# A change to a kernel

A Trainium2 kernel in raw Bass. Each change is traced through the code before it is run; then its result is given, and at the end why.

## The inputs

From the reference program:

~~~python
D_MODEL = 1024
BATCH = 1
SEQ = 256
DEPTH = 2
GRID_W = 64
CTX_LEN = 256
N_EVEN = (DEPTH + 1) // 2
N_ODD = DEPTH // 2
N_MOD = 6
FNET_GROUPS = 4
FNET_GROUP_DIM = 128
FNET_WIDTH = FNET_GROUPS * FNET_GROUP_DIM
NA_HEADS = 8
NA_HEAD_DIM = 64
NA_WIDTH = NA_HEADS * NA_HEAD_DIM
NA_KH_MAX = 8
NA_KW = 16
EVEN_IN_WIDTH = FNET_WIDTH + 3 * NA_WIDTH
EVEN_MIX_WIDTH = FNET_WIDTH + NA_WIDTH
GQA_Q_HEADS = 12
GQA_KV_HEADS = 3
GQA_HEAD_DIM = 64
GQA_Q_WIDTH = GQA_Q_HEADS * GQA_HEAD_DIM
GQA_KV_WIDTH = GQA_KV_HEADS * GQA_HEAD_DIM
Q_BLOCK = 128
ROPE_THETA = 10000.0
S5_GROUPS = 16
S5_GROUP_DIM = 16
S5_WIDTH = S5_GROUPS * S5_GROUP_DIM
S5_STATE = 64
S5_DT_MIN = 0.001
S5_DT_MAX = 0.1
ODD_IN_WIDTH = GQA_Q_WIDTH + 2 * GQA_KV_WIDTH + S5_WIDTH
ODD_MIX_WIDTH = GQA_Q_WIDTH + S5_WIDTH
D_FF_DENSE = 2816
N_EXPERTS = 8
TOP_K = 2
D_FF_EXPERT = 3584
EPS = 1e-6
NEG_INF = -1e30
kernel_name = 'hybrid_fourier_natten_gqa_s5_moe_dit'
~~~

The reference program's inputs, by name, type and shape:

~~~text
x: float32 [1, 256, 1024]
c: float32 [1, 1024]
ctx: float32 [1, 256, 1024]
c_ctx: float32 [1024]
ev_mod_w: float32 [1, 1024, 6144]
ev_mod_b: float32 [1, 6144]
ev_norm_mix: float32 [1, 1024]
ev_norm_ffn: float32 [1, 1024]
ev_w_in: float32 [1, 1024, 2048]
ev_q_gain: float32 [1, 64]
ev_k_gain: float32 [1, 64]
ev_rpb: float32 [1, 8, 15, 31]
ev_w_out: float32 [1, 1024, 1024]
ev_ffn_w1: float32 [1, 1024, 2816]
ev_ffn_w3: float32 [1, 1024, 2816]
ev_ffn_w2: float32 [1, 2816, 1024]
od_mod_w: float32 [1, 1024, 6144]
od_mod_b: float32 [1, 6144]
od_norm_mix: float32 [1, 1024]
od_norm_ffn: float32 [1, 1024]
od_w_in: float32 [1, 1024, 1408]
od_q_gain: float32 [1, 64]
od_k_gain: float32 [1, 64]
od_s5_a_re: float32 [1, 2, 16, 64]
od_s5_a_im: float32 [1, 2, 16, 64]
od_s5_log_step: float32 [1, 2, 16]
od_s5_b_re: float32 [1, 2, 16, 64, 16]
od_s5_b_im: float32 [1, 2, 16, 64, 16]
od_s5_c_re: float32 [1, 2, 16, 16, 64]
od_s5_c_im: float32 [1, 2, 16, 16, 64]
od_s5_d: float32 [1, 256]
od_s5_glu_w: float32 [1, 256, 256]
od_s5_glu_b: float32 [1, 256]
od_w_out: float32 [1, 1024, 1024]
od_router_w: float32 [1, 1024, 8]
od_router_b: float32 [1, 8]
od_exp_w1: float32 [1, 8, 1024, 3584]
od_exp_w3: float32 [1, 8, 1024, 3584]
od_exp_w2: float32 [1, 8, 3584, 1024]
~~~

## The kernel

This version passes the check below. Parts that the changes do not touch are left out, as marked.

~~~python
from contextlib import ExitStack
import numpy as np
import concourse.bass as bass
from concourse import mybir
F32 = mybir.dt.float32
F32R = mybir.dt.float32r
I32 = mybir.dt.int32
ALU = mybir.AluOpType
ACT = mybir.ActivationFunctionType
AX = mybir.AxisListType.X
P = 128
D = 1024
DC = D // P
# ... lines 14 to 17 left out
HD = 64
NA_HEADS, NA_KW, NA_DR = 8, 16, 15
ROWS = SEQ // GRID_W
QH, KVH = 12, 3
S5_GROUPS, S5_DIM, S5_STATE = 16, 16, 64
PAIRS = S5_GROUPS // 2
UNITS = 2 * PAIRS
# ... lines 25 to 28 left out
EPS = 1e-6
RPB_PAD = 127
RING, HALVES, HALF = 3, 6, 2048
# ... lines 32 to 39 stand in the diff
GATHER_AT = 8
E_UNITS = 2 * (W13_SLOTS + W2_SLOTS)
AHEAD = 3
F_UNITS = 2 * (UP_SLOTS + DOWN_SLOTS)
PASSES = ((0, 0), (0, 1), (1, 0))
RES_FFN = 8 * len(FG)
C_ID, C_REV, C_TRI, C_ONE, C_IOTA, C_MASK, C_COS, C_SIN = 0, 128, 256, 384, 512, 640, 704, 832
C_ALL = 960
V_COND, V_NORM, V_MODB, V_ARE, V_AIM, V_STEP, V_D, V_GLUB = 0, 16, 48, 144, 160, 176, 192, 194
V_HEAD, V_RB = 196, 452
V_RW = 460
V_ALL = 524
H_EQ, H_EK, H_OQ, H_OK = range(4)
M_SH1, M_SC1, M_G1, M_SH2, M_SC2, M_G2 = range(0, 48, 8)
S_R, S_PW = 21, 22
# ... lines 55 to 57 left out
def constants():
# ... lines 59 to 68 left out
    freq = 10000.0 ** (-np.arange(HD // 4, dtype=np.float32) / np.float32(HD // 4))
# ... lines 70 to 85 left out
def build(nc, a, out, stop=99):
    ctx = ExitStack()
    with ctx:
        def sb(name, shape, dt=F32):
            return ctx.enter_context(nc.sbuf_tensor(name, shape, dt))
        def sem(name):
            return ctx.enter_context(nc.semaphore(name))
        bank = [ctx.enter_context(nc.psum_tensor(f"bank{i}", [P, 512], F32)) for i in range(8)]
# ... lines 94 to 99 left out
        X = sb("X", [P, TILES, D])
        with ExitStack() as mixing:
            def mix(name, shape, dt=F32):
                return mixing.enter_context(nc.sbuf_tensor(name, shape, dt))
            S = mix("S", [P, 6656])
            HT = mix("HT", [P, 4096])
            B = mix("B", [P, FC * TOK])
        with ExitStack() as dense:
# ... lines 108 to 113 left out
            with nc.sbuf_tensor("gTr", [P, 2, max(FG), TOK], F32R) as gTr:
# ... lines 115 to 126 left out
        vec = sb("vec", [P, V_ALL])
        silc = sb("silc", [P, DC, 2])
        mod = [sb(f"mod{i}", [P, 48, 2]) for i in range(2)]
# ... lines 130 to 132 left out
        hss = sb("hss", [P, QH])
# ... lines 134 to 136 left out
        ident = cst[:, C_ID:C_ID + P]
        rev = cst[:, C_REV:C_REV + P]
        hT = HT[:, :].rearrange("p (c t) -> p c t", c=DC)
        xn = B[:, 0:TILES * D].rearrange("p (t d) -> p t d", t=TILES)
# ... lines 141 to 147 stand in the diff
        T1 = S[:, 4096:5120].rearrange("p (b n) -> p b n", b=2)
        dft = S[:, 5120:6400]
        bias = S[:, 0:1024].rearrange("p (b n) -> p b n", b=2)
        bias_raw = B[:, 8192:9216].rearrange("p (b n) -> p b n", b=2)
        prob = S[:, 1024:2560].rearrange("p (b n) -> p b n", b=3)
        pT = S[:, 2560:4608].rearrange("p (b k q) -> p b k q", b=2, k=4)
        s5v = sb("s5v", [P, 32, UNITS])
# ... lines 155 to 162 left out
        C5 = [B[:, 9984 + 512 * i:10496 + 512 * i].rearrange("p (u n) -> p u n", u=UNITS) for i in range(2)]
        gluw = B[:, 1536:2048].rearrange("p (k n) -> p k n", k=2)
# ... lines 165 to 181 stand in the diff
        gTall = B[:, 4352:6400].rearrange("p (e t) -> p e t", e=NE)
        gpick = B[:, 6400:8448].rearrange("p (t e s) -> p t e s", t=2, e=NE)
# ... lines 184 to 187 left out
        half_landed = [sem(f"half{i}_landed") for i in range(HALVES)]
        split_hi, split_lo, unit_done = sem("split_hi"), sem("split_lo"), sem("unit_done")
# ... lines 190 to 197 stand in the diff
            sem("in_psum"), sem("in_copied"), sem("in_squared"), sem("in_summed"), sem("in_normed"), sem("head_ready"))
        qk_turned, qk_act, qk_dve = sem("qk_turned"), sem("qk_act"), sem("qk_dve")
        four_a, four_t, four_b, four_o = sem("four_a"), sem("four_t"), sem("four_b"), sem("four_o")
        bias_landed = [sem("bias0_landed"), sem("bias1_landed")]
        bias_ready, bias_used = sem("bias_ready"), sem("bias_used")
        scores, row_max, exp_done, prob_ready, prob_turned, pt_ready, o_psum, o_ready = (
            sem("scores"), sem("row_max"), sem("exp_done"), sem("prob_ready"), sem("prob_turned"),
            sem("pt_ready"), sem("o_psum"), sem("o_ready"))
        gate_psum, gate_ready = sem("gate_psum"), sem("gate_ready")
        res_psum, res_gated, res_done = sem("res_psum"), sem("res_gated"), sem("res_done")
        up_silu, g_full, g_hi, g_lo = sem("up_silu"), sem("g_full"), sem("g_hi"), sem("g_lo")
        ht_hi, ht_lo = sem("ht_hi"), sem("ht_lo")
        mean_ready, root_ready = sem("mean_ready"), sem("root_ready")
        s5_rden, s5_raw, s5_c, s5_bbar, s5_turned, s5_bt_act, s5_bt_dve = (
            sem("s5_rden"), sem("s5_raw"), sem("s5_c"), sem("s5_bbar"), sem("s5_turned"),
            sem("s5_bt_act"), sem("s5_bt_dve"))
        s5_small, s5_table, s5_bu, s5_bu_used, s5_s, s5_y = (
            sem("s5_small"), sem("s5_table"), sem("s5_bu"), sem("s5_bu_used"), sem("s5_s"), sem("s5_y"))
        y5_ready, y5_gelu, glu_landed, glu_psum, glu_sig, ssm_ready = (
            sem("y5_ready"), sem("y5_gelu"), sem("glu_landed"), sem("glu_psum"), sem("glu_sig"), sem("ssm_ready"))
        logits, top_gap, top_exp, sel_ready, ranks, flag_ready = (
            sem("logits"), sem("top_gap"), sem("top_exp"), sem("sel_ready"), sem("ranks"), sem("flag_ready"))
        pick_ready, gpick_turned, gta_act, gta_dve = (
            sem("pick_ready"), sem("gpick_turned"), sem("gta_act"), sem("gta_dve"))
        e_gather, xf_act, xf_dve, xe_hi, xe_lo, e_silu, e_gated, e_turned, heT_hi, heT_lo = (
            sem("e_gather"), sem("xf_act"), sem("xf_dve"), sem("xe_hi"), sem("xe_lo"), sem("e_silu"),
            sem("e_gated"), sem("e_turned"), sem("heT_hi"), sem("heT_lo"))
        y_act, y_dve, e_scatter, e_added, gte_ready = (
            sem("y_act"), sem("y_dve"), sem("e_scatter"), sem("e_added"), sem("gte_ready"))
        final_ready, halves_reused = sem("final_ready"), sem("halves_reused")
        out_done = sem("out_done")
        block = ctx.enter_context(nc.Block())
        def part(i, h, n=HALF):
            return (WR if i == 0 else rest)[:, h % HALVES, 0:n]
        def slot(i):
            return ring[:, 2 * (i % RING):2 * (i % RING) + 2, :].rearrange("p h n -> p (h n)")
# ... lines 234 to 247 stand in the diff
            if i < S_OUT_E:
# ... lines 249 to 258 stand in the diff
        IN_COLS = [(0, 512), (512, 256), (768, 384), (1152, 256)]
        IN_JOBS = [(n, t) for n in range(4) for t in range(LAT_TILES if n < 2 else TILES)]
        ATTN_E = 4 * NA_HEADS
        def unit_width(g):
            what = F_ORDER[g]
            return HALF if what[0] == "up" else FG[what[1]] // 2 * 512
        NORMS = [(0, M_SH1, M_SC1, 4, 0), (0, M_SH2, M_SC2, 4, 8),
                 (1, M_SH1, M_SC1, 4, 8 + RES_FFN), (1, M_SH2, M_SC2, 2, 12 + RES_FFN)]
        def XN(q):
            return xnf if q == 1 else xn
        GATES = [(0, M_G1, 2), (0, M_G2, 2), (1, M_G1, 1), (1, M_G2, 1)]
        qT, kT = hT[:, 0:4], hT[:, 4:8]
        def even_jobs():
            jobs = []
            for h in range(NA_HEADS):
                rows = slice(64 * (h % 2), 64 * (h % 2) + HD)
                for t in range(2):
                    jobs.append((qT[rows, h // 2, t * P:(t + 1) * P], kT[rows, h // 2, :], TOK,
                                 [hn[:, 3, k, h * HD:(h + 1) * HD] for k in range(4)], h % 2, h, 0))
            for h in range(NA_HEADS):
                rows = slice(64 * (h % 2), 64 * (h % 2) + HD)
                for t in range(2, 4):
                    jobs.append((qT[rows, h // 2, t * P:(t + 1) * P], kT[rows, h // 2, SEQ:], CTX,
                                 [hn[:, 3, 2 + k, h * HD:(h + 1) * HD] for k in range(2)], h % 2, h, 1))
            return jobs
        EVEN_JOBS = even_jobs()
        ODD_JOBS = [(qTo[64 * (h % 2):64 * (h % 2) + HD, h // 2, t * P:(t + 1) * P],
                     kTo[64 * (h % 2):64 * (h % 2) + HD, h // 4, :], TOK,
                     [vn[:, k, (h // 4) * HD:(h // 4 + 1) * HD] for k in range(4)], h % 2, h, 0)
# ... lines 288 to 290 left out
        def _(sp):
            def load(i, parts):
                if i >= RING:
                    sp.wait_ge(*read(i - RING))
                for k, (dst, src) in enumerate(parts):
                    sp.dma_start(dst, src).then_inc(half_landed[(2 * i + k // 2) % HALVES], 16)
            def columns(i, w, lo, n):
                dst = slot(i)[:, 0:DC * n].rearrange("p (k n) -> p k n", k=DC)
                src = w.rearrange("(k p) n -> p k n", p=P)[:, :, lo:lo + n]
                load(i, [(dst[:, k:k + 2], src[:, k:k + 2]) for k in range(0, DC, 2)])
            def up_slot(i, n):
                dst = slot(i).rearrange("p (m k n) -> p m k n", m=2, k=DC)
# ... lines 303 to 305 left out
            def down_slot(i, q, d):
                k0, ks = sum(FG[:q]), FG[q] // 2
                dst = ring[:, 2 * (i % RING):2 * (i % RING) + 2, 0:ks * 512].rearrange("p h (k n) -> p h k n", k=ks)
                src = a["ev_ffn_w2"][0].rearrange("(k p) n -> p k n", p=P)[:, :, 512 * d:512 * d + 512]
# ... lines 310 to 316 stand in the diff
                columns(S_OUT_E + n, a["ev_w_out"][0], 512 * n, 512)
# ... lines 318 to 326 stand in the diff
                columns(S_OUT_O + n, a["od_w_out"][0], 512 * n, 512)
            if stop <= 14:
                return
            def expert_half(e, n, u, wait):
                h = (2 * S_MOE + u) % HALVES
                if wait:
                    sp.wait_ge(unit_done, F_UNITS + E_UNITS * n + u - HALVES + 1)
                    sp.sem_inc(halves_reused, 1)
                if u < 2 * W13_SLOTS:
                    m, k = divmod(u, 2)
                    dst = ring[:, h, :].rearrange("p (k m n) -> p k m n", k=4, m=2)
                    for i, w in enumerate((a["od_exp_w1"], a["od_exp_w3"])):
# ... lines 339 to 341 left out
                else:
                    r0 = 2 * P * (u - 2 * W13_SLOTS)
                    for i in range(2):
                        sp.dma_start(ring[:, h, i * D:(i + 1) * D],
                                     a["od_exp_w2"][0, bass.ds(e, 1), r0 + i * P:r0 + (i + 1) * P, :]
                                     .rearrange("o p n -> p (o n)")).then_inc(half_landed[h], 16)
            def expert_weights(rnd):
                for u in range(HALVES):
# ... lines 350 to 352 left out
                with sp.Fori(0, NE - 1) as e:
                    for u in range(HALVES, E_UNITS):
                        expert_half(e, e + NE * rnd, u, True)
                    for u in range(HALVES):
                        expert_half(e + 1, e + 1 + NE * rnd, u, True)
                for u in range(HALVES, E_UNITS):
# ... lines 359 to 365 left out
                sp.wait_ge(final_ready, 2 * (t + 1))
                sp.dma_start(out[0, t * P:(t + 1) * P, :], X[:, t, :]).then_inc(out_done, 16)
# ... lines 368 to 398 stand in the diff
                for c in range(DC):
                    k = DC * q + c
                    if k >= 2:
                        pe.wait_ge(ht_act if k % 2 == 0 else ht_dve, k // 2)
                    for t in range(tiles):
                        mm = pe.transpose(bank[k % 2][:, t * P:(t + 1) * P], XN(q)[:, t, c * P:(c + 1) * P], ident)
# ... lines 405 to 408 left out
            def w_in_even():
                wait_ht(0)
                for j in range(16):
# ... lines 412 to 419 left out
                    w = slot(S_IN_E + n).rearrange("p (k n) -> p k n", k=DC)
# ... lines 421 to 477 left out
            def pe_pv(jobs, r, i):
# ... lines 479 to 483 left out
                for k in range(keys // P):
                    mm = pe.matmul(bank[5 + h % 2][64 * half:64 * half + HD, 0:SEQ], vs[k], pT[:, h % 2, k, :],
                                   start=(k == 0), stop=(k == keys // P - 1))
                mm.then_inc(o_psum, 1)
            def gate_rows(q):
                layer, m, streams = GATES[q]
                k = 2 * sum(GATES[i][2] for i in range(q))
                for s in range(streams):
                    for half in range(2):
# ... lines 493 to 496 left out
                        for j in range(4):
                            c = m + 4 * half + j
                            mm = pe.matmul(bank[7][:, j * P:(j + 1) * P],
                                           mod[layer][:, c, s:s + 1].to_broadcast([P, P]), ident,
# ... lines 501 to 503 left out
            def w_out(slot0, tiles, oTv, r0):
                for half in range(2):
                    wait_slot(pe, slot0 + half)
                    w = slot(slot0 + half).rearrange("p (k n) -> p k n", k=DC)
                    for t in range(tiles):
                        r = r0 + half * tiles + t
                        if half * tiles + t >= 4:
                            pe.wait_ge(res_gated, r - 3)
                        for c in range(DC):
                            mm = pe.matmul(bank[3 + (half * tiles + t) % 4][:, :], oTv[:, c, t * P:(t + 1) * P],
                                           w[:, c, :], start=(c == 0), stop=(c == DC - 1))
                        mm.then_inc(res_psum, 1)
# ... lines 516 to 525 stand in the diff
                            q = F_ORDER[u - 1][1]
                            pe.wait_ge(res_gated, r0 + 8 * (q + 1))
                        for f in range(2):
                            for c in range(DC):
                                for x, (i, j) in enumerate(PASSES):
                                    mm = pe.matmul(bank[2 * m + f][:, :], w[i][:, c, f * P:(f + 1) * P],
                                                   hTr[:, j, c, :], start=(c == 0 and x == 0),
                                                   stop=(c == DC - 1 and x == 2))
# ... lines 534 to 541 stand in the diff
                                pe.wait_ge(g_full, k0 + FG[q])
                        for k in range(ks):
                            c = ks * kh + k
                            if d == 0:
                                pe.wait_ge(g_lo, k0 + c + 1)
                            for t in range(TILES):
                                for x, (i, j) in enumerate(PASSES):
                                    mm = pe.matmul(bank[t + (4 if d == 0 else 0)][:, :],
# ... lines 550 to 556 stand in the diff
            w_in_even()
            qk_turn_even()
            if stop <= 3:
# ... lines 560 to 577 left out
            def w_in_odd():
                wait_ht(2)
                for i, (n, t) in enumerate(IN_JOBS):
                    if t == 0:
                        wait_slot(pe, S_IN_O + n)
                    if i >= 4:
                        pe.wait_ge(*((in_normed, i + 5) if i - 4 < 8 else (in_copied, i + 1)))
                    w_ = IN_COLS[n][1]
                    w = slot(S_IN_O + n)[:, 0:DC * w_].rearrange("p (k n) -> p k n", k=DC)
# ... lines 587 to 612 left out
            def s5():
                pe.wait_ge(s5_bbar, 1)
                pe.wait_ge(in_normed, 16)
                for i in range(2):
                    for g in range(4):
                        mm = pe.transpose(bank[2 + i][:, g * P:(g + 1) * P],
                                          b_bar[i][:, 4 * g:4 * g + 4, :].rearrange("p u n -> p (u n)"), ident)
                    mm.then_inc(s5_turned, 1)
# ... lines 621 to 625 left out
                for k in range(UNITS + 1):
                    if k < UNITS:
# ... lines 628 to 646 left out
                for m in range(2):
                    for k in range(2):
# ... lines 649 to 655 stand in the diff
            if stop <= 10:
                return
# ... lines 658 to 666 left out
            w_out(S_OUT_O, 2, oTo, 8 + RES_FFN)
# ... lines 668 to 672 left out
            for t in range(2):
                for c in range(DC):
                    mm = pe.matmul(bank[2][:, 8 * t:8 * t + 8], hT[:, c, t * P:(t + 1) * P],
                                   vec[:, V_RW + 8 * c:V_RW + 8 * c + 8], start=(c == 0), stop=(c == DC - 1))
# ... lines 677 to 680 left out
            for o, parts in ((0, [(tri, 0)]), (8, [(one, 0), (tri, 1)]), (16, [(one, 0), (one, 1)])):
                for k, (m, t) in enumerate(parts):
# ... lines 683 to 701 left out
            def expert(e, rnd):
# ... lines 703 to 705 left out
                for u in range(E_UNITS):
                    pe.wait_ge(split_lo, g + u + 1)
                    w = [part(i, 2 * S_MOE + u) for i in range(2)]
                    if u < 2 * W13_SLOTS:
                        m, kh = divmod(u, 2)
# ... lines 711 to 718 left out
                        mm.then_inc(unit_done, 1)
                        if kh == 1 and m >= 1:
                            turn_hidden(n, m - 1)
                    else:
# ... lines 723 to 731 left out
                        mm.then_inc(unit_done, 1)
# ... lines 733 to 768 left out
        def _(act):
            act.dma_start(vec[:, :], a["vec"]).then_inc(vec_landed, 16)
            act.dma_start(cst[:, :], a["cst"]).then_inc(cst_landed, 16)
# ... lines 772 to 775 left out
            act.activation(silc[:, :, :], vec[:, V_COND:V_COND + 16].rearrange("p (k s) -> p k s", s=2),
                           ACT.Silu).then_inc(cond_ready, 1)
# ... lines 778 to 782 left out
            def squares(q):
                tiles, before = NORMS[q][3:5]
                if q == 0:
                    act.wait_ge(x_landed, 32)
                else:
                    act.wait_ge(res_done, before)
# ... lines 789 to 792 left out
            def modulate(q):
                layer, sh, sc = NORMS[q][0:3]
# ... lines 795 to 812 left out
            for j in range(16):
# ... lines 814 to 817 left out
                else:
                    if j - 4 >= 2:
                        act.wait_ge(in_summed, j - 5)
                    act.activation(sq[:, j % 2, :], bank[4 + j % 4][:, :], ACT.Square).then_inc(in_squared, 1)
# ... lines 822 to 853 left out
            def gate_rows(q):
                layer, m, streams = GATES[q]
                k = 2 * sum(GATES[i][2] for i in range(q))
                if q:
                    act.wait_ge(res_gated, [0, 8, 8 + RES_FFN, 12 + RES_FFN][q])
# ... lines 859 to 866 left out
                        k += 1
            attention(EVEN_JOBS, 0)
# ... lines 869 to 890 stand in the diff
                if m == 0:
                    act.wait_ge(unit_done, u + 1)
# ... lines 893 to 896 left out
                else:
                    for f in range(2):
                        act.wait_ge(g_full, 2 * n + f + 1)
                        act.activation(gTr[:, 0, (2 * n + f) % max(FG), :], gf[:, f, :], ACT.Copy).then_inc(g_hi, 1)
# ... lines 901 to 907 stand in the diff
            modulate(2)
            for i, (n, t) in enumerate(IN_JOBS):
                act.wait_ge(in_psum, 16 + i + 1)
                ps = bank[4 + i % 4]
                if n == 3:
                    act.activation(un[:, t, :], ps[:, 0:256], ACT.Copy).then_inc(in_copied, 1)
                    continue
                w_ = (512, 256, 192)[n]
                if i < 2:
# ... lines 917 to 923 stand in the diff
            for j in range(8, 18, 2):
                act.wait_ge(qk_turned, j + 1)
# ... lines 926 to 931 left out
            act.wait_ge(s5_turned, 1)
# ... lines 933 to 936 left out
            for m in range(2):
                ins = act.activation(y5[:, m, :], bank[6][:, m * SEQ:(m + 1) * SEQ], ACT.Sigmoid,
                                     bias=vec[:, V_GLUB + m:V_GLUB + m + 1])
# ... lines 940 to 953 left out
            def tasks(n, u, rnd):
                g = F_UNITS + E_UNITS * n
                if u < 2 * W13_SLOTS and u % 2 == 1:
                    m = u // 2
                    act.wait_ge(unit_done, g + u + 1)
# ... lines 959 to 965 left out
                if u == E_UNITS - 1:
                    act.wait_ge(unit_done, g + E_UNITS)
# ... lines 968 to 981 left out
            def split_unit(n, u):
                h = 2 * S_MOE + u
                act.wait_ge(half_landed[h % HALVES], 32 * (h // HALVES + 1) + n * (32 * E_UNITS // HALVES))
                act.wait_ge(unit_done, F_UNITS + E_UNITS * n + u - HALVES + 1)
                act.activation(part(0, h), ring[:, h % HALVES, :], ACT.Copy).then_inc(split_hi, 1)
            def expert(n, rnd, last):
                for u in range(1, E_UNITS):
                    if u + AHEAD < E_UNITS:
                        split_unit(n, u + AHEAD)
                    elif not last:
                        split_unit(n + 1, u + AHEAD - E_UNITS)
                    tasks(n, u, rnd)
                if not last:
                    split_unit(n + 1, AHEAD)
            def experts(rnd):
# ... lines 997 to 1001 left out
                for u in range(AHEAD + 1):
# ... lines 1003 to 1012 left out
        def _(dve):
            steps = [0]
            def step(ins):
                steps[0] += 1
                ins.then_inc(dve_step, 1)
                dve.wait_ge(dve_step, steps[0])
            roots = [0]
            def rsqrt_mean(o, sums, n):
                roots[0] += 1
# ... lines 1022 to 1036 stand in the diff
                    step(dve.tensor_scalar(coef[:, q], mod[layer][:, sc:sc + DC, :], 1.0, None, ALU.add))
                    dve.tensor_tensor(coef[:, q], coef[:, q], gain.unsqueeze(2).to_broadcast([P, DC, 2]),
                                      ALU.mult).then_inc(coef_ready, 1)
                dve.wait_ge(coef_ready, 2 * layer + 2)
            def normed(q):
                tiles = NORMS[q][3]
                dve.wait_ge(square_sum, sum(NORMS[i][3] for i in range(q + 1)))
# ... lines 1044 to 1047 left out
            def modulate(q):
                layer, sh = NORMS[q][0:2]
                for c in range(1, DC, 2):
# ... lines 1051 to 1054 left out
                    for s in range(NORMS[q][3] // 2):
                        ins = dve.tensor_scalar(dst[:, s * SEQ:(s + 1) * SEQ], bank[1][:, s * SEQ:(s + 1) * SEQ],
                                                coef[:, q, c, s:s + 1], mod[layer][:, sh + c, s:s + 1],
# ... lines 1058 to 1063 left out
            def gated_sum(half_tiles, r0, banks, buf, gate, wait):
                dve.wait_ge(gate_ready, wait)
                for k, (half, t) in enumerate(half_tiles):
                    r = r0 + k
                    if buf is tmp:
                        dve.wait_ge(res_psum, (r if r < 8 else r - RES_FFN) + 1)
                    if r >= 2:
                        dve.wait_ge(res_done, r - 1)
                    dve.tensor_tensor(buf[:, r % 2, :], bank[banks[k]][:, :],
                                      gate[:, t // 2, half * 512:(half + 1) * 512], ALU.mult).then_inc(res_gated, 1)
            dve.wait_ge(vec_landed, 16)
            are, aim = vec[:, V_ARE:V_ARE + 16], vec[:, V_AIM:V_AIM + 16]
            dve.tensor_tensor(s5v[:, 1, :], are, are, ALU.mult)
            step(dve.tensor_tensor(s5v[:, 2, :], aim, aim, ALU.mult))
            step(dve.tensor_tensor(s5v[:, 1, :], s5v[:, 1, :], s5v[:, 2, :], ALU.add))
            dve.reciprocal(s5v[:, 1, :], s5v[:, 1, :]).then_inc(s5_rden, 1)
            for hg in (H_EQ, H_OQ):
# ... lines 1081 to 1087 stand in the diff
            for j in range(4, 12):
                n, t = divmod(j, 4)
                dve.wait_ge(in_squared, j - 3)
                dve.tensor_reduce(hss[:, 0:8], sq[:, j % 2, :].rearrange("p (h d) -> p h d", d=HD), AX,
                                  ALU.add).then_inc(in_summed, 1)
                dve.wait_ge(in_summed, j - 3)
                rsqrt_mean(hss[:, 0:8], hss[:, 0:8], HD)
                dve.tensor_tensor(hn[:, n, t, :].rearrange("p (h d) -> p h d", d=HD),
                                  bank[4 + j % 4][:, :].rearrange("p (h d) -> p h d", d=HD),
                                  hss[:, 0:8].unsqueeze(2).to_broadcast([P, 8, HD]), ALU.mult).then_inc(in_normed, 1)
# ... lines 1098 to 1109 left out
            def attention(jobs, j0, oTv, c0):
                n = len(jobs)
                for r in range(n + 2):
                    i = j0 + r
                    if r < n:
# ... lines 1115 to 1124 left out
                        dve.tensor_reduce(nmax[:, i % 4:i % 4 + 1], sc[:, 0:keys], AX, ALU.max,
# ... lines 1126 to 1135 left out
            def head_out(jobs, hr, h, oTv, c0):
                half, head, s = jobs[2 * hr][4:7]
                dve.wait_ge(o_psum, h + 1)
                dve.tensor_copy(oTv[64 * half:64 * half + HD, c0 + head // 2, s * SEQ:(s + 1) * SEQ],
                                bank[5 + h % 2][64 * half:64 * half + HD, 0:SEQ]).then_inc(o_ready, 1)
# ... lines 1141 to 1145 left out
            normed(1)
            modulate(1)
# ... lines 1148 to 1154 stand in the diff
            for g in range(AHEAD):
                split(g)
            for u, what in enumerate(F_ORDER):
                if u + AHEAD < F_UNITS:
                    split(u + AHEAD)
                if what[0] == "up" and what[2] == 1:
                    n = what[1]
                    dve.wait_ge(unit_done, u + 1)
# ... lines 1163 to 1167 left out
                    for f in range(2):
                        c = (2 * n + f) % max(FG)
# ... lines 1170 to 1175 stand in the diff
                    gated_sum([(d, t) for t in range(4)], 8 + 8 * q + 4 * d, [4, 5, 6, 7] if d == 0 else [0, 1, 2, 3],
                              tmpf, GF, 8)
# ... lines 1178 to 1184 stand in the diff
            for i, (n, t) in enumerate(IN_JOBS[:8]):
# ... lines 1186 to 1192 stand in the diff
                dst = (kn[:, t, :, 0, :] if n == 2 else
                       qn[:, t, 512 * n:512 * n + w_].rearrange("p (h d) -> p h d", d=HD))
                dve.tensor_tensor(dst, bank[4 + i % 4][:, 0:w_].rearrange("p (h d) -> p h d", d=HD),
                                  hss[:, 0:heads].unsqueeze(2).to_broadcast([P, heads, HD]),
# ... lines 1197 to 1205 left out
            dve.wait_ge(s5_turned, 2)
            dve.tensor_copy(BT[1], bank[3][:, :]).then_inc(s5_bt_dve, 1)
            for k in range(UNITS):
# ... lines 1209 to 1239 left out
            dve.wait_ge(s5_y, UNITS)
# ... lines 1241 to 1292 left out
            def tasks(n, u, rnd):
# ... lines 1294 to 1305 left out
                if u == E_UNITS - 1:
                    dve.wait_ge(unit_done, g + E_UNITS)
# ... lines 1308 to 1377 left out
        def _(pool):
            steps = [0]
            def step(ins):
                steps[0] += 1
                ins.then_inc(pool_step, 1)
                pool.wait_ge(pool_step, steps[0])
            def residual(half_tiles, r0, buf):
                for k, (half, t) in enumerate(half_tiles):
                    r = r0 + k
                    pool.wait_ge(res_gated, r + 1)
                    x = X[:, t, half * 512:(half + 1) * 512]
                    pool.tensor_tensor(x, x, buf[:, r % 2, :], ALU.add).then_inc(res_done, 1)
            def cmul(o, x, y, t):
                pool.tensor_tensor(t[0], x[0], y[0], ALU.mult)
                pool.tensor_tensor(t[1], x[1], y[1], ALU.mult)
                pool.tensor_tensor(t[2], x[0], y[1], ALU.mult)
                step(pool.tensor_tensor(t[3], x[1], y[0], ALU.mult))
                pool.tensor_tensor(o[0], t[0], t[1], ALU.subtract)
                step(pool.tensor_tensor(o[1], t[2], t[3], ALU.add))
            def V(i, n=1):
                return s5v[:, i:i + n, :].rearrange("p a u -> p (a u)")
# ... lines 1399 to 1449 left out
            for j in range(8):
# ... lines 1451 to 1454 left out
                pool.tensor_tensor(v, v, vec[:, V_HEAD + hg * HD:V_HEAD + (hg + 1) * HD].unsqueeze(1)
                                   .to_broadcast([P, 8, HD]), ALU.mult).then_inc(head_ready, 1)
            if stop <= 3:
                return
            def load_bias(h):
                for t in range(2):
                    for q in range(2):
                        row = 2 * t + q
# ... lines 1463 to 1467 left out
            for h in range(NA_HEADS):
# ... lines 1469 to 1477 left out
                pool.tensor_tensor(b, raw[:, :, ::-1], cst[:, C_MASK:C_MASK + GRID_W].unsqueeze(1)
                                   .to_broadcast([P, 2 * ROWS, GRID_W]), ALU.add).then_inc(bias_ready, 1)
# ... lines 1480 to 1485 left out
            for q in range(len(FG)):
# ... lines 1487 to 1490 left out
            cf = [V(5 + i).unsqueeze(2).to_broadcast([P, UNITS, 32]) for i in range(2)]
            for i, (x, y, op) in enumerate(((0, 1, ALU.subtract), (1, 0, ALU.add))):
                pool.tensor_tensor(b_bar[i], b_raw[x], cf[0], ALU.mult)
                step(pool.tensor_tensor(b_tmp, b_raw[y], cf[1], ALU.mult))
                ins = pool.tensor_tensor(b_bar[i], b_bar[i], b_tmp, op)
# ... lines 1496 to 1501 stand in the diff
                v = (kn[:, t, :, 0, :] if n == 2 else
                     qn[:, t, 512 * n:512 * n + heads * HD].rearrange("p (h d) -> p h d", d=HD))
                hg = H_OK if n == 2 else H_OQ
                def over_heads(x, w=HD):
                    return x.unsqueeze(1).to_broadcast([P, heads, w])
                ins = pool.tensor_tensor(v, v, over_heads(vec[:, V_HEAD + hg * HD:V_HEAD + (hg + 1) * HD]), ALU.mult)
                if t < LAT_TILES:
                    step(ins)
                    cos = cst[:, C_COS + t * HD:C_COS + (t + 1) * HD]
                    sin = cst[:, C_SIN + t * HD:C_SIN + (t + 1) * HD]
                    r = rope_t[:, 0:heads * HD].rearrange("p (h d) -> p h d", d=HD)
                    pool.tensor_tensor(r[:, :, 0::2], v[:, :, 1::2], over_heads(sin[:, 0::2], HD // 2), ALU.mult)
                    step(pool.tensor_tensor(r[:, :, 1::2], v[:, :, 0::2], over_heads(sin[:, 1::2], HD // 2), ALU.mult))
# ... lines 1515 to 1517 left out
                    step(ins)
                    ins = pool.tensor_copy(kn[:, t, :, 1, :], kn[:, t, :, 0, :])
# ... lines 1520 to 1540 stand in the diff
                h = [x[:, u, :].unsqueeze(2).to_broadcast([P, 32, 16]) for x in hi]
                l = [x[:, u, :].unsqueeze(1).to_broadcast([P, 32, 16]) for x in lo]
                o = [turn[:, k % 2, i, :].rearrange("p (a b) -> p a b", a=32) for i in range(2)]
# ... lines 1544 to 1555 left out
            residual([(half, t) for half in range(2) for t in range(2)], 8 + RES_FFN, tmp)
# ... lines 1557 to 1597 left out
    for part, s in enumerate(("re", "im")):
# ... lines 1599 to 1620 left out
~~~

## The check

Each version is built for the chip and then run in the instruction-level simulator with its race detector on. The run must end, and the outputs must be finite and agree with the reference within bounds. A version can fail by a data race, a semaphore race, a deadlock, NaN or inf, wrong values, a read of memory that it has not written, or a refusal by the build. The simulator fills memory that was never written with NaN and refuses most reads of bytes that still belong to an earlier tile.

## Change 1, to the kernel above

~~~diff
--- before.py
+++ after.py
@@ -32,8 +32,7 @@
 FG = [6, 6, 6, 4]
 UP_SLOTS, DOWN_SLOTS = FC // 2, 2 * len(FG)
 S_IN_E, S_OUT_E, S_FFN = 12, 16, 18
-S_MOD = [0, S_FFN + UP_SLOTS + DOWN_SLOTS]
-S_IN_O = S_MOD[1] + 12
+S_IN_O = S_FFN + UP_SLOTS + DOWN_SLOTS + 12
 S_OUT_O = S_IN_O + 4
 S_MOE = S_OUT_O + 2
 W13_SLOTS, W2_SLOTS = EC // 2, EC // 4
@@ -141,7 +140,6 @@
         hn = B[:, 0:4 * TOK * 4].rearrange("p (n t c) -> p n t c", n=4, t=TILES)
         oT = B[:, 2048:2048 + DC * TOK].rearrange("p (c t) -> p c t", c=DC)
         G = S[:, 0:2 * D].rearrange("p (s d) -> p s d", s=2)
-        mrow = S[:, 4096:5120].rearrange("p (b n) -> p b n", b=2)
         sq = S[:, 2048:3072].rearrange("p (b n) -> p b n", b=2)
         tmp = S[:, 2048:3072].rearrange("p (b n) -> p b n", b=2)
         sil, gf = hf[:, 0:2, :], hf[:, 2:4, :]
@@ -165,17 +163,18 @@
         qTo = HT[:, 0:1536].rearrange("p (c t) -> p c t", c=6)
         kTo = HT[:, 1536:3072].rearrange("p (c t) -> p c t", c=KVH)
         s_out = HT[:, 3072:4096].rearrange("p (b i t) -> p b i t", b=2, i=2)
-        rope_t = S[:, 3072:3584]
-        b_raw = [S[:, 5120 + 512 * i:5632 + 512 * i].rearrange("p (u n) -> p u n", u=UNITS) for i in range(2)]
-        b_bar = [S[:, 512 * i:512 * i + 512].rearrange("p (u n) -> p u n", u=UNITS) for i in range(2)]
-        lo = [S[:, 256 * i:256 * i + 256].rearrange("p (u n) -> p u n", u=UNITS) for i in range(2)]
-        hi = [S[:, 512 + 512 * i:1024 + 512 * i].rearrange("p (u n) -> p u n", u=UNITS) for i in range(2)]
+        sqo = S[:, 1536:2560].rearrange("p (b n) -> p b n", b=2)
+        rope_t = S[:, 2560:3072]
+        b_raw = [S[:, 5632 + 512 * i:6144 + 512 * i].rearrange("p (u n) -> p u n", u=UNITS) for i in range(2)]
+        b_bar = [S[:, 4608 + 512 * i:5120 + 512 * i].rearrange("p (u n) -> p u n", u=UNITS) for i in range(2)]
+        lo = [S[:, 1024 + 256 * i:1280 + 256 * i].rearrange("p (u n) -> p u n", u=UNITS) for i in range(2)]
+        hi = [S[:, 512 * i:512 + 512 * i].rearrange("p (u n) -> p u n", u=UNITS) for i in range(2)]
         turn = S[:, 1536:3584].rearrange("p (b i t) -> p b i t", b=2, i=2)
         pt = [S[:, 3584 + 512 * i:4096 + 512 * i] for i in range(2)]
         z = [S[:, 4608 + 512 * i:5120 + 512 * i] for i in range(2)]
         vt = [S[:, 5632 + 512 * i:6144 + 512 * i] for i in range(2)]
-        b_tmp = S[:, 3584:4096].rearrange("p (u n) -> p u n", u=UNITS)
-        p4 = [S[:, 1536 + 256 * i:1792 + 256 * i] for i in range(4)]
+        b_tmp = S[:, 3072:3584].rearrange("p (u n) -> p u n", u=UNITS)
+        p4 = [S[:, 3584 + 256 * i:3840 + 256 * i] for i in range(4)]
         y5 = S[:, 5632:6144].rearrange("p (c t) -> p c t", c=2)
         y5s = S[:, 6144:6656].rearrange("p (c t) -> p c t", c=2)
         pick = B[:, 2048:4352].rearrange("p (t e s) -> p t e s", t=2, e=NE + 1)
@@ -190,8 +189,8 @@
         vec_landed, cst_landed, x_landed, dft_landed = (
             sem("vec_landed"), sem("cst_landed"), sem("x_landed"), sem("dft_landed"))
         dve_step, act_step, pool_step = sem("dve_step"), sem("act_step"), sem("pool_step")
-        cond_ready, mod_psum, mod_row, mod_turned, mod_ready = (
-            sem("cond_ready"), sem("mod_psum"), sem("mod_row"), sem("mod_turned"), sem("mod_ready"))
+        cond_ready, mod_psum, mod_ready = (
+            sem("cond_ready"), sem("mod_psum"), sem("mod_ready"))
         coef_ready, square_sum, xn_ready, xn_turned, ht_act, ht_dve = (
             sem("coef_ready"), sem("square_sum"), sem("xn_ready"), sem("xn_turned"), sem("ht_act"), sem("ht_dve"))
         in_psum, in_copied, in_squared, in_summed, in_normed, head_ready = (
@@ -234,14 +233,20 @@
         def wait_slot(eng, i):
             for h in (2 * i, 2 * i + 1):
                 eng.wait_ge(half_landed[h % HALVES], 32 * (h // HALVES + 1))
-        F_ORDER, F_SLOTS = [], []
-        for q, ks in enumerate(FG):
-            for n in range(sum(FG[:q]) // 2, sum(FG[:q + 1]) // 2):
-                F_SLOTS.append(("up", n))
-                F_ORDER += [("up", n, m) for m in range(2)]
-            for d in range(2):
-                F_SLOTS.append(("down", q, d))
-                F_ORDER += [("down", q, d, kh) for kh in range(2)]
+        F_SLOTS, F_ORDER, F_HALF, F_MODS, mods = [], [], [], {}, 0
+        for q in range(len(FG)):
+            ups = [("up", n) for n in range(sum(FG[:q]) // 2, sum(FG[:q + 1]) // 2)]
+            for j, what in enumerate(ups + [("down", q, d) for d in range(2)]):
+                for at_end in (False, True):
+                    if at_end:
+                        F_HALF += [2 * (S_FFN + len(F_SLOTS)) + h for h in range(2)]
+                        F_ORDER += [what + (h,) for h in range(2)]
+                        F_SLOTS.append(what)
+                    if j < len(ups) and (at_end or (j == 0 and len(ups) == 2)):
+                        F_MODS[len(F_ORDER)] = mods
+                        F_SLOTS.append(("mod", mods))
+                        mods += 1
+        S_MOD = [list(range(12)), [S_FFN + i for i, what in enumerate(F_SLOTS) if what[0] == "mod"]]
         def read(i):
             if i < S_IN_E:
                 return mod_psum, i + 1
@@ -249,10 +254,10 @@
                 return in_psum, 4 * (i - S_IN_E + 1)
             if i < S_FFN:
                 return res_psum, 4 * (i - S_OUT_E + 1)
-            if i < S_MOD[1]:
-                return unit_done, 2 * (i - S_FFN + 1)
+            if i in S_MOD[1]:
+                return mod_psum, 12 + S_MOD[1].index(i) + 1
             if i < S_IN_O:
-                return mod_psum, 12 + i - S_MOD[1] + 1
+                return unit_done, F_HALF.index(2 * i + 1) + 1
             if i < S_OUT_O:
                 return in_psum, 16 + [2, 4, 8, 12][i - S_IN_O]
             return res_psum, 8 + 2 * (i - S_OUT_O + 1)
@@ -310,7 +315,7 @@
                 load(i, [(dst[:, h, k:e], src[:, k0 + ks * h + k:k0 + ks * h + e])
                          for h in range(2) for k, e in ((0, 1), (1, ks))])
             for n in range(12):
-                columns(S_MOD[0] + n, a["ev_mod_w"][0], 512 * n, 512)
+                columns(n, a["ev_mod_w"][0], 512 * n, 512)
             for n in range(4):
                 columns(S_IN_E + n, a["ev_w_in"][0], 512 * n, 512)
             for n in range(2):
@@ -318,9 +323,10 @@
             if stop <= 6:
                 return
             for j, what in enumerate(F_SLOTS):
-                (up_slot if what[0] == "up" else down_slot)(S_FFN + j, *what[1:])
-            for n in range(12):
-                columns(S_MOD[1] + n, a["od_mod_w"][0], 512 * n, 512)
+                if what[0] == "mod":
+                    columns(S_FFN + j, a["od_mod_w"][0], 512 * what[1], 512)
+                else:
+                    (up_slot if what[0] == "up" else down_slot)(S_FFN + j, *what[1:])
             for n, (lo_, w_) in enumerate(IN_COLS):
                 columns(S_IN_O + n, a["od_w_in"][0], lo_, w_)
             for n in range(2):
@@ -368,31 +374,15 @@
             sp.wait_ge(out_done, 16 * LAT_TILES)
         @block.tensor
         def _(pe):
-            def modulation(layer):
-                if layer == 0:
-                    pe.wait_ge(cond_ready, 1)
-                    pe.wait_ge(cst_landed, 16)
-                else:
-                    pe.wait_ge(res_gated, 8 + RES_FFN - 4)
-                for n in range(13):
-                    k = 12 * layer + n
-                    if n < 12:
-                        wait_slot(pe, S_MOD[layer] + n)
-                        if k >= 2:
-                            pe.wait_ge(mod_row, k - 1)
-                        w = slot(S_MOD[layer] + n).rearrange("p (k n) -> p k n", k=DC)
-                        for c in range(DC):
-                            mm = pe.matmul(bank[4 * layer + k % 2][0:2, :], silc[:, c, :], w[:, c, :],
-                                           start=(c == 0), stop=(c == DC - 1))
-                        mm.then_inc(mod_psum, 1)
-                    if n >= 1:
-                        pe.wait_ge(mod_row, k)
-                        for j in range(4):
-                            col = 8 * (n - 1) + 2 * j
-                            mm = pe.transpose(bank[4 * layer + 2][:, col:col + 2], mrow[0:2, (k - 1) % 2, j * P:(j + 1) * P],
-                                              ident[0:2, 0:2])
-                        if n == 12:
-                            mm.then_inc(mod_turned, 1)
+            def modulation(layer, n):
+                wait_slot(pe, S_MOD[layer][n])
+                w = slot(S_MOD[layer][n]).rearrange("p (k n) -> p k n", k=DC)
+                for j in range(4):
+                    col = 8 * n + 2 * j
+                    for c in range(DC):
+                        mm = pe.matmul(bank[2 + 2 * layer][:, col:col + 2], w[:, c, j * P:(j + 1) * P], silc[:, c, :],
+                                       start=(c == 0), stop=(c == DC - 1))
+                mm.then_inc(mod_psum, 1)
             def norm_turn(q):
                 tiles = NORMS[q][3]
                 pe.wait_ge(xn_ready, sum(NORMS[i][3] for i in range(q + 1)))
@@ -516,10 +506,15 @@
             def dense_swiglu(r0):
                 pe.wait_ge(ht_lo, DC)
                 for u, what in enumerate(F_ORDER):
+                    if u in F_MODS:
+                        n = F_MODS[u]
+                        if n % 3 == 0:
+                            pe.wait_ge(res_gated, r0 + max(8 * (n // 3) - 4, 0))
+                        modulation(1, n)
                     pe.wait_ge(split_lo, u + 1)
                     if what[0] == "up":
                         n, m = what[1:]
-                        w = [part(i, 2 * S_FFN + u).rearrange("p (k n) -> p k n", k=DC) for i in range(2)]
+                        w = [part(i, F_HALF[u]).rearrange("p (k n) -> p k n", k=DC) for i in range(2)]
                         if n:
                             pe.wait_ge(up_silu if m == 0 else g_full, 2 * n)
                         if u and F_ORDER[u - 1][0] == "down":
@@ -534,8 +529,10 @@
                     else:
                         q, d, kh = what[1:]
                         k0, ks = sum(FG[:q]), FG[q] // 2
-                        w = [part(i, 2 * S_FFN + u, ks * 512).rearrange("p (k n) -> p k n", k=ks) for i in range(2)]
+                        w = [part(i, F_HALF[u], ks * 512).rearrange("p (k n) -> p k n", k=ks) for i in range(2)]
                         if kh == 0:
+                            if d == 0:
+                                pe.wait_ge(mod_ready, 1 + q + 1)
                             if d == 0 and q:
                                 pe.wait_ge(res_gated, r0 + 8 * q - 4)
                             if d == 1:
@@ -550,7 +547,10 @@
                                                    gTr[:, i, c, t * P:(t + 1) * P], w[j][:, k, :],
                                                    start=(c == 0 and x == 0), stop=(c == FG[q] - 1 and x == 2))
                     mm.then_inc(unit_done, 1)
-            modulation(0)
+            pe.wait_ge(cond_ready, 1)
+            for n in range(12):
+                modulation(0, n)
+            pe.wait_ge(cst_landed, 16)
             if stop <= 1:
                 return
             norm_turn(0)
@@ -649,7 +649,6 @@
                         mm = pe.matmul(bank[6][:, m * SEQ:(m + 1) * SEQ], gluw[:, k, m * P:(m + 1) * P], y5s[:, k, :],
                                        start=(k == 0), stop=(k == 1))
                 mm.then_inc(glu_psum, 1)
-            modulation(1)
             norm_turn(2)
             w_in_odd()
             turn_odd()
@@ -869,22 +868,24 @@
             if stop <= 4:
                 return
             gate_rows(0)
-            def split(g, h):
+            def split(g):
+                h = F_HALF[g]
                 act.wait_ge(half_landed[h % HALVES], 32 * (h // HALVES + 1))
-                if g >= HALVES:
-                    act.wait_ge(unit_done, g - HALVES + 1)
+                before = [i for i in range(g) if (F_HALF[i] - h) % HALVES == 0]
+                if before:
+                    act.wait_ge(unit_done, before[-1] + 1)
                 n = unit_width(g)
                 act.activation(part(0, h, n), ring[:, h % HALVES, 0:n], ACT.Copy).then_inc(split_hi, 1)
             squares(1)
             modulate(1)
             gate_rows(1)
             for g in range(AHEAD):
-                split(g, 2 * S_FFN + g)
+                split(g)
             if stop <= 6:
                 return
             for u, what in enumerate(F_ORDER):
                 if u + AHEAD < F_UNITS:
-                    split(u + AHEAD, 2 * S_FFN + u + AHEAD)
+                    split(u + AHEAD)
                 if what[0] == "down":
                     continue
                 n, m = what[1:]
@@ -901,7 +902,7 @@
             if stop <= 8:
                 return
             squares(2)
-            act.dma_start(S[:, 5120:6144].rearrange("p (i n) -> p i n", i=2),
+            act.dma_start(S[:, 5632:6656].rearrange("p (i n) -> p i n", i=2),
                           a["s5b"].rearrange("i p n -> p i n")).then_inc(s5_raw, 16)
             act.dma_start(B[:, 9984:11008].rearrange("p (i n) -> p i n", i=2),
                           a["s5c"].rearrange("i p n -> p i n")).then_inc(s5_raw, 16)
@@ -917,7 +918,7 @@
                     act.wait_ge(in_summed, 8)
                 else:
                     act.wait_ge(in_summed, 8 + i - 1)
-                act.activation(sq[:, i % 2, 0:w_], ps[:, 0:w_], ACT.Square).then_inc(in_squared, 1)
+                act.activation(sqo[:, i % 2, 0:w_], ps[:, 0:w_], ACT.Square).then_inc(in_squared, 1)
                 if n == 2:
                     act.activation(vn[:, t, :], ps[:, 192:384], ACT.Copy).then_inc(in_copied, 1)
                 root(hss[:, 0:w_ // HD])
@@ -1022,15 +1023,14 @@
                 dve.tensor_scalar(o, sums, 1.0 / n, EPS, ALU.mult, ALU.add).then_inc(mean_ready, 1)
                 dve.wait_ge(root_ready, roots[0])
                 step(dve.reciprocal(o, o))
-            def modulation(layer):
-                for n in range(12):
-                    k = 12 * layer + n
-                    dve.wait_ge(mod_psum, k + 1)
-                    dve.tensor_copy(mrow[0:2, k % 2, :], bank[4 * layer + k % 2][0:2, :]).then_inc(mod_row, 1)
-                dve.wait_ge(mod_turned, layer + 1)
-                b = vec[:, V_MODB + 48 * layer:V_MODB + 48 * layer + 48]
-                step(dve.tensor_tensor(mod[layer][:, :, :], bank[4 * layer + 2][:, 0:96].rearrange("p (c s) -> p c s", s=2),
-                                       b.unsqueeze(2).to_broadcast([P, 48, 2]), ALU.add))
+            def modulated(layer, n0, n1):
+                dve.wait_ge(mod_psum, 12 * layer + n1)
+                b = vec[:, V_MODB + 48 * layer + 4 * n0:V_MODB + 48 * layer + 4 * n1]
+                dve.tensor_tensor(mod[layer][:, 4 * n0:4 * n1, :],
+                                  bank[2 + 2 * layer][:, 8 * n0:8 * n1].rearrange("p (c s) -> p c s", s=2),
+                                  b.unsqueeze(2).to_broadcast([P, 4 * (n1 - n0), 2]), ALU.add).then_inc(mod_ready, 1)
+            def coefficients(layer):
+                dve.wait_ge(mod_ready, (1, 1 + len(FG))[layer])
                 for q in (2 * layer, 2 * layer + 1):
                     sc = NORMS[q][2]
                     gain = vec[:, V_NORM + DC * q:V_NORM + DC * q + DC]
@@ -1081,7 +1081,8 @@
                 g = vec[:, V_HEAD + hg * HD:V_HEAD + (hg + 1) * HD]
                 step(dve.tensor_scalar(g, g, HD ** -0.5, None, ALU.mult))
             normed(0)
-            modulation(0)
+            modulated(0, 0, 12)
+            coefficients(0)
             if stop <= 1:
                 return
             modulate(0)
@@ -1148,7 +1149,7 @@
             if stop <= 6:
                 return
             def split(g):
-                h, n = 2 * S_FFN + g, unit_width(g)
+                h, n = F_HALF[g], unit_width(g)
                 dve.wait_ge(split_hi, g + 1)
                 dve.tensor_tensor(part(1, h, n), ring[:, h % HALVES, 0:n], part(0, h, n).bitcast(F32),
                                   ALU.subtract).then_inc(split_lo, 1)
@@ -1170,6 +1171,11 @@
                         dve.wait_ge(g_hi, 2 * n + f + 1)
                         dve.tensor_tensor(gTr[:, 1, c, :], gf[:, f, :], gTr[:, 0, c, :].bitcast(F32),
                                           ALU.subtract).then_inc(g_lo, 1)
+                if what[0] == "up" and F_ORDER[u + 1][0] == "down":
+                    q = F_ORDER[u + 1][1]
+                    modulated(1, 3 * q, 3 * q + 3)
+                    if q == len(FG) - 1:
+                        coefficients(1)
                 if what[0] == "down" and what[3] == 1:
                     q, d = what[1:3]
                     dve.wait_ge(unit_done, u + 1)
@@ -1178,7 +1184,6 @@
             if stop <= 8:
                 return
             normed(2)
-            modulation(1)
             dve.wait_ge(s5_raw, 32)
             dve.tensor_scalar(C5[1], C5[1], -1.0, None, ALU.mult).then_inc(s5_c, 1)
             modulate(2)
@@ -1186,7 +1191,7 @@
                 heads = (8, 4, 3)[n]
                 w_ = heads * HD
                 dve.wait_ge(in_squared, 8 + i + 1)
-                dve.tensor_reduce(hss[:, 0:heads], sq[:, i % 2, 0:w_].rearrange("p (h d) -> p h d", d=HD), AX,
+                dve.tensor_reduce(hss[:, 0:heads], sqo[:, i % 2, 0:w_].rearrange("p (h d) -> p h d", d=HD), AX,
                                   ALU.add).then_inc(in_summed, 1)
                 dve.wait_ge(in_summed, 8 + i + 1)
                 rsqrt_mean(hss[:, 0:heads], hss[:, 0:heads], HD)
@@ -1496,6 +1501,20 @@
                 if i == 0:
                     step(ins)
             ins.then_inc(s5_bbar, 1)
+            def powers(tab, m, n, row):
+                pw = [V(row + i).unsqueeze(2).to_broadcast([P, UNITS, m]) for i in range(2)]
+                t = [x[:, 0:UNITS * m].rearrange("p (u n) -> p u n", u=UNITS) for x in p4]
+                cmul([x[:, :, m:2 * m] for x in tab], [x[:, :, 0:m] for x in tab], pw, t)
+            for tab in (lo, hi):
+                for i in range(2):
+                    step(pool.memset(tab[i][:, :, 0:1], 1.0 - i))
+            for k in range(9):
+                row = S_PW
+                tab, m = (lo, 1 << k) if k < 4 else (hi, 1 << (k - 4))
+                powers(tab, m, 2 * m, row)
+                if k < 8:
+                    cmul((V(S_PW), V(S_PW + 1)), (V(S_PW), V(S_PW + 1)), (V(S_PW), V(S_PW + 1)),
+                         [V(11), V(12), V(13), V(14)])
             for i, (n, t) in enumerate(IN_JOBS[:8]):
                 heads = (8, 4, 3)[n]
                 pool.wait_ge(in_normed, 8 + i + 1)
@@ -1520,21 +1539,6 @@
                 ins.then_inc(head_ready, 1)
             if stop <= 10:
                 return
-            pool.wait_ge(s5_turned, 2)
-            def powers(tab, m, n, row):
-                pw = [V(row + i).unsqueeze(2).to_broadcast([P, UNITS, m]) for i in range(2)]
-                t = [x[:, 0:UNITS * m].rearrange("p (u n) -> p u n", u=UNITS) for x in p4]
-                cmul([x[:, :, m:2 * m] for x in tab], [x[:, :, 0:m] for x in tab], pw, t)
-            for tab in (lo, hi):
-                for i in range(2):
-                    step(pool.memset(tab[i][:, :, 0:1], 1.0 - i))
-            for k in range(9):
-                row = S_PW
-                tab, m = (lo, 1 << k) if k < 4 else (hi, 1 << (k - 4))
-                powers(tab, m, 2 * m, row)
-                if k < 8:
-                    cmul((V(S_PW), V(S_PW + 1)), (V(S_PW), V(S_PW + 1)), (V(S_PW), V(S_PW + 1)),
-                         [V(11), V(12), V(13), V(14)])
             for k in range(UNITS):
                 j, d = divmod(k, 2)
                 u = PAIRS * d + j
~~~

### Trace

1. Hunks in order.
   - Constants: `S_MOD` goes and `S_IN_O` becomes a sum.
   - `mrow` goes.
   - New S layout: `sqo`, `rope_t`, `b_raw`, `b_bar`, `lo`, `hi`, `b_tmp`, `p4`.
   - Semaphores `mod_row` and `mod_turned` go.
   - `F_SLOTS`, `F_ORDER`, `F_HALF`, `F_MODS` and `S_MOD` are rebuilt, and `read` follows them.
   - SP loads the odd modulation weights among the FFN slots.
   - PE `modulation` makes weights stationary and writes bank 2 or 4; `dense_swiglu` calls it; the late call goes.
   - ACT `split` waits by `F_HALF`; the s5b DMA moves; squares go to `sqo`.
   - DVE gets `modulated` and `coefficients`.
   - Pool makes `powers` before the IN_JOBS loop, and `pool.wait_ge(s5_turned, 2)` goes.

2. Slot lists. FG 6,6,6,4 gives ups 3,3,3,2. With three ups a mod follows each, so `F_MODS` starts {2:0, 4:1, 6:2}. Units 6 to 9 are the downs, and the next keys are 12, 14, 16. Group 3 has two ups, so one mod precedes the first (key 30) and one follows each (32, 34). That makes 12 mods, three per group, with no duplicate key. Slots: 19 + 12 = 31, so `S_IN_O` = 18 + 11 + 8 + 12 = 49 agrees, and `S_MOE` keeps its value. `F_HALF` is appended before `F_SLOTS.append(what)`, so it names the right slot.

3. Modulation values. `bank[2 + 2 * layer][:, col:col + 2]` gets w.T @ silc with K=128, M=128, N=2. Column 8n+2j holds chunk 4n+j and both streams. DVE rearranges `"p (c s) -> p c s"` over 8*n0 to 8*n1 against chunks 4*n0 to 4*n1, so the order matches. Each start clears bits over the whole bank, but the Trainium skill's PSUM page says bits are cleared and not data, and every group of eight matmuls finishes before the next starts. Earlier columns survive. Legal: fp32 SBUF operands, PSUM output, one PSUM tensor input on DVE.

4. Bank 2, layer 0. DVE reads after `mod_psum` 12. Can PE reuse bank 2 earlier? `norm_turn(0)` uses banks 0 and 1, then `wait_ht(0)` needs modulated data that follows `coefficients(0)`. Closed. `cst_landed` moves behind the matmuls, which use no constant, and stands before the first transpose.

5. Bank 4, layer 1. Ups use banks 0 to 3, down d=0 banks 4 to 7, down d=1 banks 0 to 3.
   - n=0 waits `res_gated` 8, which covers the even `w_out` readers.
   - n=3 waits 8+4 = 12: group 0's d=0 sums are r=8..11, so all four are read.
   - n=9 waits 28: group 2's d=0 sums are r=24..27.
   - Against down: PE waits `mod_ready` 1+q+1 at d=0, kh=0; DVE makes it after `mod_psum` 12+3q+3.
   
   Every overwrite and every PE/DVE pair on bank 4 is ordered.

6. Deadlock at the group end? DVE calls `modulated` in the iteration of the last up with m=1 and waits for mod 3q+2. PE issues that mod right after that unit, before the down's `split_lo` wait, and only needs its slot. So DVE's wait needs no later DVE work. `F_ORDER[u + 1][0] == "down"` is true only at m=1. The counts 1, 2, 3, 4, 5 reach the 5 of `coefficients(1)`.

7. Ring waits. SP loads slot i after `read(i - 3)`; slot order equals PE's consumption order. Middle trip: slots 7 down1 (units 8,9), 8 up3 (10,11), 9 mod3, 10 up4 (12,13). ACT at u=9 splits unit 12; its load waits `unit_done` 10, which is unit 9. Unit 9 needs splits up to 9, earlier hidden-state work and, through unit 6, `mod_ready` 2, so it finishes. Case of a mod at i-3: slot 9 mod3 frees slot 12 up5 (units 14,15). ACT at u=11 waits for unit 14's load, hence mod3, which PE runs before unit 12 and after unit 11. Mod3 waits `res_gated` 12, made at DVE iteration 7. Group 3: mod9 runs before unit 30 with `res_gated` 28 from an earlier down. No cycle.

8. Split buffers. For g=12 the earlier unit on half 14%6... correction in step 9.

9. Correction: slot 10 relative to S_FFN=18 is slot 28, halves 56 and 57, modulo 6 equal to 2 and 3. Slot 7 is 25, halves 50 and 51, also 2 and 3. So `before[-1]` for g=12 is 8, and the wait is `unit_done` 9. Mods are never adjacent, so the distance is at least four units, beyond AHEAD. DVE follows through `split_hi`. PE uses the same `F_HALF[u]`. The `half_landed` target counts 32 per slot on each half, mods included, and SP adds to it only after the previous user has finished. Closed. The preload now writes half 4 instead of half 2 at g=2. ACT is then past `squares(1)`, which waits `res_done`; the dense layout is left out, so nothing more follows.

10. Removed waits at the odd layer. PE loses `res_gated` 36 and the `mod_row` waits. `norm_turn(2)` waits `xn_ready`, which depends on all final sums, so banks 0 and 1 are free. Banks 4 to 7 were read before that too. `mod[1]` and its coefficients are finished in the last up of group 3, before DVE reaches `modulate(2)`; `coef_ready` is still raised afterward.

11. S map in the odd phase, in floats: hi 0–1024, lo 1024–1536, sqo 1536–2560, rope_t 2560–3072, b_tmp 3072–3584, p4 3584–4608, b_bar 4608–5632, b_raw 5632–6656. They are disjoint and end at S's 6656. Sizes: hi 16*32 = 512 each, lo 16*16 = 256 each, p4 needs at most UNITS*16 = 256. The s5b DMA writes 5632:6656, matching `b_raw`, after `squares(2)` waited for the last residual.

12. Earlier powers without `s5_turned`: what did that wait protect? It kept lo/hi off the old b_bar at 0–1024. New b_bar lies apart from lo, hi, p4, turn (1536–3584) and pt (3584–4608). z overlaps b_bar at 4608–5632, so who writes z? DVE waits `s5_turned` 2 before its unit loop; the lines naming z's writer are left out, and the printed Pool loop writes `turn`. If Pool wrote z, the removed wait would matter; the printed lines do not show it.

13. turn against sqo: Pool's first turn write follows the IN_JOBS loop, whose last trip waits `in_normed` 16. DVE's reduction of sqo precedes that through `in_summed`. rope_t and b_tmp are Pool's own: the last `cmul`, which follows b_tmp's last use, is stepped, and the `step(ins)` before the `kn` copy follows rope_t's last use. lo[0] and hi[0] are memset before `powers` reads them; S_PW rows come from the same engine as before. G at 0–2048 overlapped the old tables over the same 0–1536 range, and turn beyond it, so its later writer meets no longer lifetime at the end.

14. Weighing: bank ordering, ring progress, counts and layout all close. The riskiest new access is the modulation into bank 4 between FFN groups, closed by the `res_gated` wait at n%3==0 and `pe.wait_ge(mod_ready, 1 + q + 1)`. The remaining risk is z over b_bar and hidden aliases in the dense region. The forecast is a pass.

Verdict before the run: it passes the check (chance of passing: 80 in 100).

### Result

The version passed the check.

## Why change 1 passed

A near version deadlocked:

~~~text
DeadlockException: Deadlock detected!
simulate(): machine quiescent with 53 timeline(s) still parked — deadlock:
  core 0 I-12252: parked on SemWait { wait: SyncWait { sync_type: semaphore, id: 153, ant_name: Some("res_gated"), wait_mode: sem_ge_imm, wait_value: Some(33), wait_reg: None }, receive_overhead_ns: 35 }
  core 0 I-285: parked on SemWait { wait: SyncWait { sync_type: semaphore, id: 108, ant_name: Some("unit_done"), wait_mode: sem_ge_imm, wait_value: Some(34), wait_reg: None }, receive_overhead_ns: 0 }
[cut]
~~~

From that version to this one:

~~~diff
--- before.py
+++ after.py
@@ -238,11 +238,13 @@
             ups = [("up", n) for n in range(sum(FG[:q]) // 2, sum(FG[:q + 1]) // 2)]
             for j, what in enumerate(ups + [("down", q, d) for d in range(2)]):
-                F_HALF += [2 * (S_FFN + len(F_SLOTS)) + h for h in range(2)]
-                F_ORDER += [what + (h,) for h in range(2)]
-                F_SLOTS.append(what)
-                for k in range((j < len(ups)) + (j == len(ups) - 1) * (3 - len(ups))):
-                    F_MODS.setdefault(len(F_ORDER), []).append(mods)
-                    F_SLOTS.append(("mod", mods))
-                    mods += 1
+                for at_end in (False, True):
+                    if at_end:
+                        F_HALF += [2 * (S_FFN + len(F_SLOTS)) + h for h in range(2)]
+                        F_ORDER += [what + (h,) for h in range(2)]
+                        F_SLOTS.append(what)
+                    if j < len(ups) and (at_end or (j == 0 and len(ups) == 2)):
+                        F_MODS[len(F_ORDER)] = mods
+                        F_SLOTS.append(("mod", mods))
+                        mods += 1
         S_MOD = [list(range(12)), [S_FFN + i for i, what in enumerate(F_SLOTS) if what[0] == "mod"]]
         def read(i):
@@ -505,5 +507,6 @@
                 pe.wait_ge(ht_lo, DC)
                 for u, what in enumerate(F_ORDER):
-                    for n in F_MODS.get(u, ()):
+                    if u in F_MODS:
+                        n = F_MODS[u]
                         if n % 3 == 0:
                             pe.wait_ge(res_gated, r0 + max(8 * (n // 3) - 4, 0))
~~~

It holds because the third modulation slot of the two-up last group is placed before its first up: `if j < len(ups) and (at_end or (j == 0 and len(ups) == 2))`. The rule comes from the code: SP reloads a ring slot only after `sp.wait_ge(*read(i - RING))`, with `RING` 3, and ACT and DVE run `split(u + AHEAD)` before unit u's own work.

Counted from `S_FFN`, slots 24 to 30 are mod 9, up 9, mod 10, up 10, mod 11, down 0, down 1. Down 0 (slot 29, units 34 and 35) waits for slot 26, mod 10, which PE runs after unit 31 and before unit 32.

The near version gave slots 24 to 28 as up 9, mod 9, up 10, mod 10, mod 11. Slot 29 then waited for up 10, units 32 and 33: `unit_done` 34, the value at which I-285 is parked. Unit 33 waits `g_full` 20, which DVE makes at u=31, but only after `split(34)`; that needs ACT's `split(34)`, which needs slot 29 loaded. The cycle closes.

I-12252 on `res_gated` 33 is likely Pool's residual for r=32, the last group's first sum, held up behind it. The message does not name its engine.

The trace in hindsight. Step 7 decided the ring, but its "No cycle" rested on slots 10 and 12 and on mod 9's `res_gated` 28; the trip that broke the near version, slot 29 back to slot 26, was not run. Step 9's "Mods are never adjacent" is the property the near version lacked, yet it was used there for the split buffers. Step 14 then named bank 4 as the riskiest place, which the near run does not support.

Step 9's preload of half 4 against the dense layout and step 12's writer of z rested on left-out lines. The pass settles both for the simulator's check only. A run on a chip is not run.

To carry over. When slots of a new kind are interleaved into a ring that is loaded in order and prepared some units ahead, follow each slot back by the ring's depth, the shorter last group included, and check that its release does not need work queued behind that same preparation.
